# A change to a kernel

A Trainium2 kernel in raw Bass. Each change is traced through the code before it is run; then its result is given, and at the end why.

## The inputs

From the reference program:

~~~python
D_MODEL = 2048
BATCH = 1
SEQ = 256
DEPTH = 2
MIX = D_MODEL
D_MLA = MIX // 2
D_CONV = MIX - D_MLA
N_HEADS = 8
NOPE_DIM = 128
ROPE_DIM = 64
V_DIM = D_MLA // N_HEADS
QK_DIM = NOPE_DIM + ROPE_DIM
Q_LORA = 512
KV_LORA = 256
ROPE_THETA = 10000.0
Q_BLOCK = 128
CONV_K = 31
IN_COLS = Q_LORA + KV_LORA + ROPE_DIM + D_MLA + 2 * D_CONV + D_CONV
EPS = 1e-6
DEPTH_2 = 1
GRID_W = 64
D_MIX = D_MODEL
NH_A = 4
DH_A = D_MIX // 2 // NH_A
W_A = NH_A * DH_A
NH_B = 8
DH_B = (D_MIX - W_A) // NH_B
W_B = NH_B * DH_B
CHUNK = 64
WIN_ROWS_MAX = 8
WIN_COLS = 16
D_FF = ((8 * D_MODEL // 3 + 255) // 256) * 256
CONV_W = 3
N_MOD = 6
N_GATES = 4 * NH_A
IN_SIZES = (W_A, W_A, W_A, W_A, N_GATES, W_B, W_B, W_B)
IN_COLS_2 = sum(IN_SIZES)
IN_SPLITS = tuple(int(s) for s in np.cumsum(IN_SIZES)[:-1])
_drawn_inputs = setup_inputs
def setup_inputs(seed=0):
    out = dict(first_inputs(seed))
    for name, value in second_inputs(seed + 1).items():
        if name != "x":
            out[name + "_2"] = value
    return out
def setup_inputs(seed=0):
    import zlib
    import numpy as np
    out = dict(_drawn_inputs(seed))
    spreads = {}
    factors = {'ada_b': 2.794,
     'q_lat_g': 8.0,
     'kv_lat_g': 3.987,
     'q_norm_g': 8.0,
     'k_norm_g': 8.0,
     'glu_b': 8.0,
     'dw_b': 5.653,
     'conv_ln_g': 3.042,
     'conv_ln_b': 8.0,
     'b_pw': 5.612,
     'g_norm1_2': 8.0,
     'g_head_a_2': 45.2,
     'rpb_2': 8.0,
     'g_norm2_2': 8.0,
     'conv_b_2': 23.698,
     'g_final_2': 8.595}
    for name, (base, spread) in spreads.items():
        noise = np.random.default_rng([zlib.crc32(name.encode()), seed]).standard_normal(out[name].shape)
        drawn = base * np.exp(spread * noise) if base else spread * noise
        out[name] = __import__('jax').numpy.asarray(drawn.astype(out[name].dtype))
    for name, factor in factors.items():
        out[name] = (out[name] * factor).astype(out[name].dtype)
    return out
~~~

## The kernel

This version passes the check below. Parts that the changes do not touch are left out, as marked.

~~~python
from contextlib import ExitStack
import math
import concourse.bass as bass
from concourse import mybir
F32 = mybir.dt.float32
F32R = mybir.dt.float32r
I32 = mybir.dt.int32
ALU = mybir.AluOpType
ACT = mybir.ActivationFunctionType
AX_X = mybir.AxisListType.X
P = 128
T = 256
TT = T // P
DM = 2048
KT = DM // P
LAYERS = 2
NH = 8
# ... lines 18 to 20 left out
DC = 1024
CT = DC // P
TAPS = 31
NHA, DHA = 4, 256
DFF = 5632
FT = DFF // P
GRID = 64
ROWS = T // GRID
# ... lines 29 to 31 left out
CB = 256
UK = 4
UNIT = UK * CB
WB = 512
RAW, PARTS = 8, 4
GROUP = 2048
AC = 1024
CB2 = GROUP // AC
AU = DM * CB2 // P
AC_T = AC // P
ASLOTS = 4
# ... lines 43 to 49 stand in the diff
STAGES = NH + 5
GAP_MOD = {1: 4, 2: 7, 3: 10}
GAP_FIRST = 6
ZEROED_EARLY = (2,)
ZEROED_POOL = (5, 11)
# ... lines 55 to 62 left out
class Product:
    def __init__(self, name, weights, blocks, cols, units, body, kind, hi, lo, col, ada=None, early=False, last_early=False):
        self.name, self.weights, self.blocks, self.cols = name, weights, blocks, cols
        self.native, self.unsplit = lo is None, 0
        self.units, self.body, self.kind, self.hi, self.lo = units, body, kind, hi, lo
        self.col, self.ada = col, ada
# ... lines 69 to 74 left out
def program(nc, a, out):
    ctx = ExitStack()
    base = -(-nc.sbuf_base // 32) * 32
    with ctx:
        def at(name, kb, shape, dt=F32):
            return nc.alloc_sbuf_tensor_at(name, shape, dt, offset=base + int(kb * 1024))
# ... lines 81 to 88 left out
        h_hi = at("h_hi", 80, [P, KT, T], F32R)
        h_lo = at("h_lo", 96, [P, KT, T], F32R)
# ... lines 91 to 95 left out
        m_hi = at("m_hi", 96, [P, CT, T], F32R)
        m_lo = at("m_lo", 104, [P, CT, T], F32R)
        ident = at("ident", 112, [P, P])
# ... lines 99 to 125 left out
        dwT = at("dwT", W0 + 29, [P, LAYERS, CT, TAPS])
# ... lines 127 to 131 left out
        gate, cgate = mixsrc[:, 0:CT, :], mixsrc[:, CT:KT, :]
# ... lines 133 to 138 left out
        UW = TAPS - 1 + T
        u_pad = at("u_pad", W1 + 16, [P, CT, UW])
# ... lines 141 to 144 left out
        W2 = W1 + 16 + CT * UW * 4 / 1024
# ... lines 146 to 155 left out
        ln_sq = at("ln_sq", W2 + 12, [P, CT, T])
        sig = at("sig", W2 + 24, [P, 2, T])
        conv = at("conv", W2 + 24, [P, CT, T])
        wrap = at("wrap", W2 + 24, [P, 2, TT, HALF])
        B1 = W0 + 28
        lower = at("lower", W0 + 26, [P, TT, T])
        scr2 = at("scr2", B1, [P, KT, T])
        qaT = at("qaT", B1, [P, CT, T])
        qbT = at("qbT", B1 + 8, [P, NH, T])
        kbT = at("kbT", B1 + 16, [P, NH, T])
        vb_tok = at("vb_tok", B1 + 24, [P, TT, DC])
        bias = at("bias", B1 + 32, [P, 2, NH, ROWS, GRID])
        logit2 = at("logit2", B1 + 48, [P, HEADS_AHEAD, TT, T])
        probT2 = at("probT2", B1 + 56, [P, 2, TT, T])
        zrow = at("zrow", B1 + 60, [P, P])
        hA = at("hA", B1 + 16, [P, CT, T])
        kaT = at("kaT", B1 + 24, [P, CT, T])
        va_tok = at("va_tok", B1 + 32, [P, TT, DC])
# ... lines 174 to 190 stand in the diff
        wts = at("wts", 103, [P, 2, TT, T])
        den = at("den", 107, [P, 2, T])
        htmp = at("htmp", 109, [P, 2, T])
        G_hi = at("G_hi", W0, [P, FT, T], F32R)
        G_lo = at("G_lo", W0 + 44, [P, FT, T], F32R)
# ... lines 196 to 203 left out
        bankS, bankT, bankO = bank("bankS"), bank("bankT"), bank("bankO")
        ring3 = [bankS, bankT, bankO]
# ... lines 206 to 258 left out
        o_read = sem("o_read")
# ... lines 260 to 267 left out
        rows_ready = sem("rows_ready")
        soft_ready = sem("soft_ready")
        rows_done = sem("rows_done")
# ... lines 271 to 283 left out
        gate_bias_loaded = sem("gate_bias_loaded")
# ... lines 285 to 296 left out
        full = [(k, UK) for k in range(0, KT, UK)]
        prods = []
        def product(*args, **kw):
            g = Product(*args, **kw)
            if prods:
                g.u0 = prods[-1].u0 + prods[-1].blocks * len(prods[-1].units)
                g.b0 = prods[-1].b0 + prods[-1].blocks
                g.unsplit = prods[-1].unsplit + prods[-1].native * prods[-1].blocks * len(prods[-1].units)
            prods.append(g)
            return g
        def plain(start):
            return lambda i, k, B: start + (i * B + k) * CB
        O_ROPE, O_GATE = QLORA + KVLORA, QLORA + KVLORA + ROPE
        O_U, O_CG = O_GATE + DC, O_GATE + 3 * DC
        G = {}
        for l in range(LAYERS):
            wi = a["w_in"][l]
            G["lat", l] = product("lat", wi, 3, CB, full, 3, "a", h_hi, h_lo, plain(0), ada=(2 + 3 * l, 0, 1))
            G["krope", l] = product("krope", wi, 1, ROPE, full, 1, "s", h_hi, h_lo, plain(O_ROPE), ada=(2 + 3 * l, 12, 1))
            G["ua", l] = product("ua", wi, 4, CB, full, 2, "a", h_hi, h_lo,
                                 lambda i, k, B: O_U + i * CB + (1 - k) * DC, ada=(2 + 3 * l, 16, 1))
            G["ub", l] = product("ub", wi, 4, CB, full, 2, "a", h_hi, h_lo,
                                 lambda i, k, B: O_U + 2 * CB + i * CB + (1 - k) * DC, ada=(3 + 3 * l, 0, 1))
            G["gate", l] = product("gate", wi, 4, CB, full, 4, "a", h_hi, h_lo, plain(O_GATE))
            G["cgate", l] = product("cgate", wi, 4, CB, full, 4, "a", h_full, None, plain(O_CG))
            G["kv", l] = product("kv", a["w_kv_up"][l], 8, CB, [(0, 2)], 8, "b", lat[:, 4:6, :], None, plain(0))
            G["q", l] = product("q", a["w_q_up"][l], 4, 2 * QK, [(0, 2), (2, 2)], 4, "b",
                                lat[:, 0:4, :], None, lambda i, k, B: (i * B + k) * 2 * QK,
                                ada=(3 + 3 * l, 16, 1))
            G["pw", l] = product("pw", a["w_pw"][l], 4, CB, full[0:2], 4, "a", conv, None, plain(0),
                                 ada=(3 + 3 * l, 24, 1))
            G["outca", l] = product("outca", a["w_out"][l, DC:2 * DC], 4, CB, full[0:2], 4, "a", cgate, None, plain(0),
                                    ada=(4 + 3 * l, 0, 2))
            G["outcb", l] = product("outcb", a["w_out"][l, DC:2 * DC], 4, CB, full[0:2], 4, "a", cgate, None, plain(DM // 2),
                                    ada=(4 + 3 * l, 16, 2))
            G["outm", l] = product("outm", a["w_out"][l, 0:DC], 8, CB, full[0:2], 4, "a", m_hi, m_lo, plain(0), last_early=True)
        w2 = a["w_in_2"][0]
        O_KA, O_VA, O_OA, O_G = DC, 2 * DC, 3 * DC, 4 * DC
        O_QB = O_G + 4 * NHA
        G["qb"] = product("qb", w2, 4, CB, full, 2, "a", h_hi, h_lo, plain(O_QB))
# ... lines 337 to 346 stand in the diff
                             plain(0), last_early=True)
        G["upa"] = product("upa", a["w_up_2"][0], 2 * UP_FIRST, CB, full, 2, "a", h_hi, h_lo,
                           lambda i, k, B: i * CB + (1 - k) * DFF, ada=(11, 0, 0.5), early=True)
        G["upb"] = product("upb", a["w_up_2"][0], FT - 2 * UP_FIRST, CB, full, 2, "a", h_hi, h_lo,
                           lambda i, k, B: UP_FIRST * CB + i * CB + (1 - k) * DFF, early=True)
        G["down"] = product("down", a["w_down_2"][0], DM // WB, WB, [(k, 2) for k in range(0, FT, 2)], DM // WB, "b",
                            G_hi, G_lo, lambda i, k, B: (i * B + k) * WB)
        after = {id(g): n for g, n in zip(prods, prods[1:] + [None])}
        PA, PB, PC = 236, 348, 476
# ... lines 356 to 367 left out
        uses += [u for h in range(NHA) for u in (f"den{h}_0", f"den{h}_1", f"hA{h}")]
        uses += ["norm3", "mod11"]
        USE = {n: i for i, n in enumerate(uses)}
# ... lines 371 to 375 left out
        X_TR, PAR_TR, KR_TR, QK_TR, Y_TR = 0, 8, [11, 28], [12, 29], 45
# ... lines 377 to 393 left out
        def rows_of(n):
            w, grp, _ = groups[n]
            return w[:, grp * GROUP:(grp + 1) * GROUP].rearrange("(k j) (c n) -> k c j n", j=AU, c=CB2)
        def none(i, k):
            pass
        def bodies(e, g, step):
# ... lines 400 to 407 left out
        def ahead(e, g, prep, finish, beside=None):
# ... lines 409 to 433 left out
        def wait_out(e, g):
            for p in range(2):
                e.wait_ge(g_free[p], 2 * ((g.b0 + g.blocks + 1 - p) // 2))
# ... lines 437 to 445 left out
        def tile_of(t, i, k, q, B, first=0):
            return t[:, bass.ds(i * (2 * B) + (2 * k + q + first), 1), :].rearrange("p a b -> p (a b)")
        def col_of(t, i, k, q, B, first):
            return t[:, bass.ds(i * (2 * B) + (2 * k + q + first), 1)]
        def units_beside(before, u, units):
            if before is None:
                return range(0)
            g, _, k = before
# ... lines 454 to 466 left out
        def _(sp):
# ... lines 468 to 474 left out
            def load(g, i, k, before=None, _=None, __=None):
                if g is G["upa"] and before[0] is not g:
                    sp.wait_ge(hA_ready, NHA)
                for u, (k0, nk) in enumerate(g.units):
# ... lines 479 to 483 left out
                    dst = w_raw[:, fixed % RAW, 0:nk * g.cols].rearrange("p (k n) -> p k n", k=nk)
                    sp.dma_start(dst, src).then_inc(w_loaded[fixed % RAW], 16)
# ... lines 486 to 506 left out
        def _(pool):
            steps = [0]
            def link(ins):
                steps[0] += 1
                ins.then_inc(pool_step, 1)
                pool.wait_ge(pool_step, steps[0])
            pool.memset(ident[:], 0.0).then_inc(ident_zero, 1)
            pool.wait_ge(ident_zero, 1)
            pool.affine_select(out=ident[:], in_=ident[:], compare_op=ALU.not_equal, fill=1.0, base=0,
# ... lines 516 to 546 left out
            for r in range(ROWS):
                g0 = GRID * (r % 2)
                for h in range(NH):
                    src = bass.AP(rpb_pad.tensor, (h * (2 * WIN_ROWS - 1) + WIN_ROWS - 1 - r) * PAD,
                                  [[1, GRID], [PAD, ROWS], [1, GRID]])
                    pool.dma_start(bias[g0:g0 + GRID, r // 2, h], src).then_inc(bias_loaded, 16)
            pool.wait_ge(bias_loaded, 16 * ROWS * NH)
            every = bias[:].rearrange("p t h r c -> p (t h r) c")
            nv, near, outer = 2 * NH * ROWS, WIN_COLS // 2, GRID - WIN_COLS
            for g0 in range(0, P, GRID):
                left = every[g0:g0 + GRID, :, 0:outer]
                link(pool.affine_select(out=left, in_=left, compare_op=ALU.is_ge, fill=FAR,
                                        base=near - (GRID - 1), pattern=[[0, nv], [1, outer]],
                                        channel_multiplier=1))
                right = every[g0:g0 + GRID, :, WIN_COLS:GRID]
                ins = pool.affine_select(out=right, in_=right, compare_op=ALU.is_ge, fill=FAR,
# ... lines 563 to 569 stand in the diff
            pool.dma_start(g_bias[:], a["b_gates_2"][0].rearrange("(k r) -> r k", r=NHA),
                           allow_slow_non_contiguous=True).then_inc(gate_bias_loaded, 16)
            pool.memset(one_row[:], 1.0).then_inc(sel_done, 1)
            pool.wait_ge(gap_summed, 3)
            pool.memset(acc_of(GAP_MOD[3] + 1)[:], 0.0).then_inc(ada_zeroed, 1)
# ... lines 575 to 582 left out
        def _(act):
            steps = [0]
            def link(ins):
                steps[0] += 1
                ins.then_inc(act_step, 1)
                act.wait_ge(act_step, steps[0])
            for n, v in enumerate((a["c"], a["c_2"])):
# ... lines 590 to 594 left out
            for s, vs in enumerate(par_sources):
# ... lines 596 to 600 left out
            for l in range(LAYERS):
                act.dma_start(dw_rows[:, l, :], a["dw_w"][l]).then_inc(const_loaded, 16)
                for s, v in enumerate((a["q_norm_g"], a["k_norm_g"])):
# ... lines 604 to 607 left out
            def tr_copy(n, dst, gain=1.0):
                act.wait_ge(tr_ready, n + 1)
                sz = 1
                for d in dst.shape[1:]:
                    sz *= d
                src = ring3[n % 3][0:dst.shape[0], 0:sz]
                if len(dst.shape) == 3:
                    src = src.rearrange("p (a b) -> p a b", b=dst.shape[2])
                act.activation(dst, src, ACT.Copy, scale=gain).then_inc(tr_read, 1)
            def prep(g, i, k, before=None, beside=None, done=None):
                for u, (k0, nk) in enumerate(g.units):
# ... lines 619 to 621 left out
                    if not g.native:
# ... lines 623 to 626 left out
                        act.activation(w_hi[:, fixed % PARTS, 0:sz], w_raw[:, fixed % RAW, 0:sz],
                                       ACT.Copy).then_inc(w_hi_done, 1)
# ... lines 629 to 633 left out
            def halves(g, dst, func, bias_of=None, view=lambda x: x, beside=None):
                def finish(i, k):
                    wait_full(act, g, i, k)
                    for q in range(2):
                        kw = {} if bias_of is None else {"bias": bias_of(i, k, q)}
                        freed(act.activation(dst(i, k, q), view(half(g, k, q)), func, **kw), g, k)
                ahead(act, g, prep, finish, beside)
            def narrow(g, dst):
                def finish(i, k):
                    wait_full(act, g, i, k)
                    for q in range(2):
                        cols = slice(q * P, (q + 1) * P)
                        freed(act.activation(dst[:, cols], half(g, k, 0)[:, cols], ACT.Copy), g, k)
                ahead(act, g, prep, finish)
            def norm_root(r, buf):
# ... lines 649 to 653 left out
                act.activation(rstd[:, 0, :], stat[:, 0:T], ACT.Sqrt, scale=1.0 / DM,
                               bias=eps_t[:]).then_inc(stat_read, 1)
            def norm(r, buf, shift):
                if r:
                    norm_root(r, buf)
                if shift is not None:
                    for t in range(KT):
                        act.wait_ge(t_ready, KT * r + t + 1)
                        act.activation(h_hi[:, t, :], buf[:, t, :], ACT.Identity,
                                       bias=mod[:, shift, t:t + 1]).then_inc(h_hi_ready, 1)
# ... lines 664 to 672 left out
            def attention(at_, lg, pt):
                def stage(_, s):
# ... lines 675 to 684 left out
                    if 0 <= h < NH:
                        n = NH * at_ + h
                        act.wait_ge(pt_ready, n + 1)
                        act.activation(pt[:, n % 2], bankT[:].rearrange("p (t q) -> p t q", t=TT),
                                       ACT.Copy).then_inc(pt_out, 1)
                return stage
            def split_hi(src, hi):
                act.activation(hi, src, ACT.Copy).then_inc(mix_hi_done, 1)
# ... lines 693 to 702 left out
            for l in range(LAYERS):
# ... lines 704 to 716 left out
                def gate_of_u(i, k, g, l=l, p0=p0):
# ... lines 718 to 721 left out
                    for q in range(2):
                        ins = act.activation(sig[:, q, :], half(g, k, q), ACT.Sigmoid,
                                             bias=par[:, bass.ds(i * 2 + p0 + 78 + q + (4 if g is G["ub", l] else 0), 1)])
# ... lines 725 to 748 left out
                def qk_root(s):
                    act.activation(ss[:, s, :], ss[:, s, :], ACT.Sqrt, scale=1.0 / QK,
                                   bias=eps_t[:]).then_inc(qk_std, 1)
                def channel_norm(_, n, l=l, p0=p0):
                    if n == VAR_STEP + 1:
                        stat_wait(act, f"var{l}")
                        act.activation(rstd[:, 0, :], stat[:, 0:T], ACT.Sqrt, scale=1.0 / DC,
                                       bias=eps_t[:]).then_inc(stat_read, 1)
                    if n == VAR_STEP + 3:
                        for c in range(CT):
                            if c % 4 == 0:
                                act.wait_ge(ln_scaled, 2 * l + c // 4 + 1)
                            act.activation(conv[:, c, :], conv[:, c, :], ACT.Silu, scale=par[:, p0 + 94 + c:p0 + 95 + c],
                                           bias=par[:, p0 + 102 + c:p0 + 103 + c]).then_inc(un_ready, 1)
# ... lines 763 to 765 left out
                act.activation(k_tok[:, :, :, NOPE:QK], krope[:].unsqueeze(2).to_broadcast([P, TT, NH, ROPE]),
                               ACT.Copy).then_inc(k_rope_out, 1)
                g = G["q", l]
                def q_out(i, k, g=g, l=l):
# ... lines 770 to 772 left out
                    for q in range(2):
# ... lines 774 to 780 left out
                        freed(act.activation(q_tok[:, q, 2 * k:2 * k + 2, :], src.rearrange("p (h d) -> p h d", h=2),
                                             ACT.Copy), g, k)
# ... lines 783 to 785 left out
                ahead(act, G["pw", l], prep, none)
                for b in range(16):
                    dst = (qnT, knT, qrT, krT)[b // 4]
                    c = PQ + 2 * l + b // 4
                    tr_copy(QK_TR[l] + b, dst[0:(P, ROPE)[b // 8], 2 * (b % 4):2 * (b % 4) + 2, :],
                            par[:, c:c + 1] if b < 8 else 1.0)
                attend = attention(l, logit, probT)
                def attend_and_split(_, s, l=l, attend=attend):
                    attend(0, s)
                    if s >= STAGES:
                        act.wait_ge(o_read, NH * (l + 1))
                        j = 4 * (s - STAGES)
                        if j < CT:
                            split_hi(gate[:, j:j + 4, :], m_hi[:, j:j + 4, :])
                ahead(act, G["outca", l], prep, none, attend_and_split)
                ahead(act, G["outcb", l], prep, none, lambda _, s: attend_and_split(_, s + HALF_STEPS))
                squares(G["outm", l], l + 1)
            norm(2, scr2, 6)
            flip = lambda x: x.rearrange("p (r c) -> p r c", c=GRID)
            halves(G["qb"], lambda i, k, q: flip(tile_of(qbT, i, k, q, 2))[:, :, ::-1], ACT.Copy, view=flip)
            halves(G["kb"], lambda i, k, q: tile_of(kbT, i, k, q, 2), ACT.Copy)
            halves(G["vb"], lambda i, k, q: vb_tok[:, q, bass.ds(i * (2 * CB) + k * CB, CB)], ACT.Copy)
# ... lines 808 to 847 stand in the diff
            def head_root(h):
                stat_wait(act, f"hA{h}")
                act.activation(hstd[:, h % 2, :], stat[:, 0:T], ACT.Sqrt, scale=1.0 / DHA,
                               bias=eps_t[:]).then_inc(stat_read, 1)
            def head_high(h):
# ... lines 853 to 861 stand in the diff
                for q in range(2):
                    if k == 0:
                        wait_read(act, g, i, 0, q)
                        act.activation(glu[:, q, :], glu[:, q, :], ACT.Gelu,
                                       bias=par[:, bass.ds(i * 2 + 2 * i0 + PB + 40 + q, 1)]).then_inc(glu_out, 1)
                    else:
                        wait_read(act, g, i, 1, q)
                        act.activation(tile_of(G_hi, i, 0, q, 1, 2 * i0), glu[:, q, :], ACT.Copy).then_inc(G_hi_done, 1)
            ahead(act, G["upa"], prep, lambda i, k: glu_act(i, k, G["upa"], 0))
            ahead(act, G["upb"], prep, lambda i, k: glu_act(i, k, G["upb"], UP_FIRST))
            def rows_in(_, v):
# ... lines 873 to 883 left out
            act.activation(rsums[:, 0, :], sums[:, 0, :], ACT.Sqrt, scale=1.0 / DM, bias=eps_t[:]).then_inc(row_root, 1)
            act.wait_ge(row_scale, 1)
            for t in range(TT):
                act.activation(y_rows[:, t, 0:DM - WB], y_rows[:, t, 0:DM - WB], ACT.Copy,
                               scale=negmax[:, 0, t:t + 1]).then_inc(y_scaled, 1)
        @block.vector
        def _(dve):
            steps = [0]
            def link(ins):
                steps[0] += 1
                ins.then_inc(dve_step, 1)
                dve.wait_ge(dve_step, steps[0])
# ... lines 896 to 905 left out
            def mod_out(n):
                stat_wait(dve, f"mod{n}")
                b = groups[n][2]
                ins = dve.tensor_tensor(by_half(mod[:, n, :]), summed_halves(stat), by_half(par[:, b:b + KT]), ALU.add)
                ins.then_inc(stat_read, 1)
                dve.wait_ge(stat_read, USE[f"mod{n}"] + 1)
# ... lines 912 to 937 left out
            def through(g, finish=none, beside=None):
                if g.ada is not None and g.ada[1] == 0:
                    if g.ada[0] in ZEROED_POOL:
                        dve.wait_ge(ada_zeroed, g.ada[0] + 1)
                    elif g.ada[0] not in ZEROED_EARLY:
                        ada_zero(g.ada[0])
                ahead(dve, g, prep, finish, beside)
# ... lines 945 to 970 left out
            def attention(at_, lg, scale_of, mask_of, finish):
                def stage(_, s):
# ... lines 973 to 994 left out
                    if 0 <= h < NH:
                        dve.wait_ge(o_ready, NH * at_ + h + 1)
                        finish(h, bankO[:, 0:T]).then_inc(o_read, 1)
# ... lines 998 to 1032 left out
            dve.reduce_sum(halves_of, ident[:].rearrange("p (k c) -> p c k", c=CB2), AX_X).then_inc(halves_done, 1)
# ... lines 1034 to 1058 left out
            for l in range(LAYERS):
# ... lines 1060 to 1064 left out
                def value_of_u(i, k, g, l=l, p0=p0):
# ... lines 1066 to 1070 left out
                    for q in range(2):
                        dst = u_pad[:, bass.ds(i * 2 + q + first, 1), TAPS - 1:UW].rearrange("p a b -> p (a b)")
# ... lines 1073 to 1084 left out
                def convolve(steps, l=l, p0=p0):
                    for n in steps:
                        pair, k = divmod(n, TAPS)
                        for c in range(2):
# ... lines 1089 to 1093 left out
                            else:
                                dve.wait_ge(conv_tap, CT * TAPS * l + 2 * (n - 1) + c + 1)
# ... lines 1096 to 1106 left out
                dve.wait_ge(conv_tap, CT * TAPS * (l + 1))
# ... lines 1108 to 1149 left out
                def channel_norm(_, n, l=l):
# ... lines 1151 to 1158 left out
                through(G["q", l], none, channel_norm)
# ... lines 1160 to 1172 left out
                through(g, pw_out)
# ... lines 1174 to 1177 left out
                def attend_and_split(_, s, attend=attend):
                    attend(0, s)
                    j = 4 * (s - STAGES - 1)
                    if 0 <= j < CT:
                        split_lo(gate[:, j:j + 4, :], m_hi[:, j:j + 4, :], m_lo[:, j:j + 4, :])
                through(G["outca", l], residual(G["outca", l], 3 * l + 2), attend_and_split)
                through(G["outcb", l], residual(G["outcb", l], 3 * l + 2, DM // 2 // P),
                        lambda _, s: attend_and_split(_, s + HALF_STEPS))
                mod_out(3 * l + 3)
                through(G["outm", l], residual(G["outm", l], 3 * l + 2, r=l + 1), squares_before_last(G["outm", l], l + 1))
            norm(2, scr2, PA + 96, 7, 6)
            through(G["qb"])
            through(G["kb"])
            through(G["vb"])
            wait_out(dve, G["vb"])
            dve.wait_ge(bias_masked, 2)
            flip = lambda x: x.rearrange("p (r c) -> p r c", c=GRID)
            attend = attention(2, logit2, lambda h: [(slice(0, TT), P ** -0.5)], lambda h: bias[:, :, h].rearrange("p t r c -> p t (r c)"),
                               lambda h, o: dve.tensor_copy(flip(qbT[:, h, :])[:, :, ::-1], flip(o)))
            def attend_and_sum(_, s, attend=attend):
                attend(_, s)
# ... lines 1199 to 1209 stand in the diff
                dve.wait_ge(soft_ready, 1)
                dve.wait_ge(sel_done, 1)
                link(dve.scalar_tensor_tensor(out=f_row[:], in0=f_row[:], scalar=0.0, in1=l_row[:],
                                              op0=ALU.min, op1=ALU.subtract))
                for d in range(2):
                    ins = dve.tensor_tensor_scan(way[d](b_row[:, d, :]), one_row[:], way[d](f_row[:, d, :]), 0.0,
                                                 ALU.mult, ALU.add)
                link(ins)
                link(dve.tensor_tensor(i_row[:], i_row[:], b_row[:], ALU.subtract))
                for d in range(2):
                    ins = dve.tensor_tensor_scan(way[d](m_row[:, d, 0, :]), one_row[:], way[d](i_row[:, d, :]), -3e38,
                                                 ALU.mult, ALU.max)
                link(ins)
                link(dve.tensor_tensor(m_row[:, :, 1, :], m_row[:, :, 0, :], b_row[:], ALU.add))
                dve.tensor_scalar(m_row[:, :, 0, :], m_row[:, :, 0, :], -1.0, None, ALU.mult).then_inc(rows_done, 1)
            def head_decay(n):
                dve.wait_ge(row_bcast, n + 1)
                dve.tensor_tensor(decay[:, n % 2], bankT[:, 0:T].unsqueeze(1).to_broadcast([P, TT, T]),
                                  (lower, causal)[n % 2][:], ALU.add).then_inc(decay_in, 1)
            def head_weights(n):
                d = n % 2
                dve.wait_ge(decay_done, n + 1)
                dve.scalar_tensor_tensor(out=wts[:, d], in0=pairT(bankS[:]), scalar=DHA ** -0.5, in1=decay[:, d],
                                         op0=ALU.mult, op1=ALU.mult).then_inc(wts_ready, 1)
            def head_output(n):
                h, d = divmod(n, 2)
                stat_wait(dve, f"den{h}_{d}")
# ... lines 1237 to 1239 left out
                dve.wait_ge(stat_read, USE[f"den{h}_{d}"] + 1)
                link(dve.reciprocal(den[:, d, :], den[:, d, :]))
                dve.wait_ge(num_ready, n + 1)
                inv = den[:, d:d + 1, :].to_broadcast([P, 2, T])
                dst = hA[:, 2 * h:2 * h + 2, :] if d == 0 else htmp[:]
                dve.tensor_tensor(dst, pairT(bankO[:]), inv, ALU.mult).then_inc(num_read, 1)
                dve.wait_ge(num_read, n + 1)
                if d:
# ... lines 1248 to 1256 stand in the diff
                            head_output(2 * h - 2)
                            head_output(2 * h - 1)
                        if h < NHA:
                            head_decay(2 * h)
                        if h >= 3:
                            head_low(h - 3)
                        if h >= 2:
                            head_norm(h - 2)
                    elif h < NHA and step == 1:
                        head_decay(2 * h + 1)
# ... lines 1267 to 1272 stand in the diff
                for c in (2 * h, 2 * h + 1):
                    ins = dve.scalar_tensor_tensor(out=hA[:, c, :], in0=hA[:, c, :], scalar=par[:, PB + c:PB + c + 1],
                                                   in1=hstd[:, h % 2, :], op0=ALU.mult, op1=ALU.mult)
                link(ins)
                dve.tensor_tensor(hA[:, 2 * h:2 * h + 2, :], hA[:, 2 * h:2 * h + 2, :], oaT[:, 2 * h:2 * h + 2, :],
# ... lines 1278 to 1289 stand in the diff
                wait_full(dve, g, i, k)
                for q in range(2):
                    if k == 0:
                        src, acc = half(g, k, q), glu[:, q, :]
                        w = [par[:, bass.ds(i * 2 + 2 * i0 + first + q, 1)] for first in (PB + 84, PC, PC + FT)]
# ... lines 1295 to 1306 left out
                if k == 1:
                    for q in range(2):
                        dve.wait_ge(G_hi_done, i * 2 + (2 * i0 + q + 1))
                        dve.tensor_tensor(tile_of(G_lo, i, 0, q, 1, 2 * i0), glu[:, q, :],
                                          tile_of(G_hi, i, 0, q, 1, 2 * i0).bitcast(F32), ALU.subtract).then_inc(G_ready, 1)
                    dve.wait_ge(G_ready, i * 2 + (2 * i0 + 2))
            through(G["upa"], lambda i, k: glu_dve(i, k, G["upa"], 0))
            mod_out(11)
            through(G["upb"], lambda i, k: glu_dve(i, k, G["upb"], UP_FIRST))
# ... lines 1316 to 1333 left out
            through(G["down"], row_residual)
# ... lines 1335 to 1346 left out
        def _(pe):
            def multiply(g, beside=None, ready=None, by_tile=False):
                def step(i, k):
                    b = g.b0 + k
                    if b >= 2:
                        pe.wait_ge(g_free[b % 2], i * g.body + 2 * (b // 2))
                    for u, (k0, nk) in enumerate(g.units):
                        n, fixed = g.unit(i, k, u)
                        tiles = by_tile and k == 0
                        if ready is not None and k == 0 and not by_tile:
                            pe.wait_ge(ready[0], ready[1](k0 + nk))
                        if g.native:
                            wait_loaded(pe, g, i, k, u)
                            slots = [w_raw[:, fixed % RAW]]
                        else:
                            pe.wait_ge(w_split, n + 1 - g.unsplit)
                            slots = [w_hi[:, fixed % PARTS], w_lo[:, fixed % PARTS]]
                        ws = [w[:, 0:nk * g.cols].rearrange("p (k n) -> p k n", k=nk) for w in slots]
                        qs, ts = range(1 if g.kind == "s" else 2), range(nk)
                        order = [(q, t) for t in ts for q in qs] if tiles else [(q, t) for q in qs for t in ts]
                        for q, t in order:
                            if tiles and q == 0:
                                pe.wait_ge(ready[0], ready[1](k0 + t + 1))
                            kt = k0 + t
                            if g.kind == "s":
                                pick = lambda w, x: (w[:, t, :], x[:, kt, :])
                            elif g.kind == "a":
                                pick = lambda w, x: (w[:, t, q * P:(q + 1) * P], x[:, kt, :])
                            else:
                                pick = lambda w, x: (x[:, kt, q * P:(q + 1) * P], w[:, t, :])
                            parts = [(ws[0], g.hi)] if g.native else [(ws[0], g.hi), (ws[0], g.lo), (ws[1], g.hi)]
                            for j, (w, x) in enumerate(parts):
                                left, right = pick(w, x)
                                last = pe.matmul(half(g, k, q), left, right, start=(kt == 0 and j == 0),
                                                 stop=(u == len(g.units) - 1 and t == nk - 1 and j == len(parts) - 1))
                        last.then_inc(w_used, 1)
                        if beside is not None:
                            beside(i, k * len(g.units) + u)
                bodies(pe, g, step)
# ... lines 1386 to 1430 left out
            def attention(at_, scores, v_of, lg, pt, skip=False):
                def stage(_, s):
# ... lines 1433 to 1437 left out
                    if 0 <= h < NH:
                        n = NH * at_ + h
                        pe.wait_ge(pt_out, n + 1)
                        if h:
                            pe.wait_ge(o_read, n)
# ... lines 1443 to 1462 left out
            for b in range(8):
                dst = tr_bank(X_TR + b)
# ... lines 1465 to 1471 left out
            for b, ss_ in enumerate(((0, 1, 2), (3, 4))):
                dst = tr_bank(PAR_TR + b)
# ... lines 1474 to 1479 left out
            dst = tr_bank(PAR_TR + 2)
# ... lines 1481 to 1489 left out
            for l in range(LAYERS):
# ... lines 1491 to 1496 left out
                dst = tr_bank(KR_TR[l])
# ... lines 1498 to 1510 left out
                def mean(pair, l=l):
                    if pair == 0:
                        stat_write(pe, f"mean{l}")
                    pe.wait_ge(conv_tap, CT * TAPS * l + 2 * TAPS * (pair + 1))
                    for c in (2 * pair, 2 * pair + 1):
                        last = pe.matmul(stat[:, 0:T], ones[:], conv[:, c, :], start=(c == 0), stop=(c == CT - 1))
                    if pair == CT // 2 - 1:
                        last.then_inc(stat_ready, 1)
                multiply(G["cgate", l], lambda _, n: mean(MEAN_STEPS.index(n)) if n in MEAN_STEPS else None)
                pe.wait_ge(lat_ready, l + 1)
                multiply(G["kv", l])
                def variance(_, n):
                    if n == LAST_MEAN_STEP:
                        mean(CT // 2 - 1)
                    if n == VAR_STEP:
                        pe.wait_ge(ln_squared, l + 1)
                        summed(f"var{l}", [ln_sq[:, c, :] for c in range(CT)])
                multiply(G["q", l], variance)
                multiply(G["pw", l], ready=(un_ready, lambda t: CT * l + t))
                wait_out(pe, G["q", l])
                for b in range(16):
                    if b in (4, 8):
                        pe.wait_ge(qk_ready, 2 * l + b // 4)
                    dst = tr_bank(QK_TR[l] + b)
                    c0, c1 = ((0, NOPE), (NOPE, QK))[b // 8]
                    for j in range(2):
                        for t in range(TT):
                            last = pe.transpose(dst[0:c1 - c0, j * T + t * P:j * T + (t + 1) * P],
                                                (q_tok, k_tok)[b // 4 % 2][:, t, 2 * (b % 4) + j, c0:c1], ident[:])
                    last.then_inc(tr_ready, 1)
                pe.wait_ge(tr_read, QK_TR[l] + 16)
                def scores(h):
                    for t in range(TT):
                        keys = (t + 1) * P
                        o = bankS[:, t * T:t * T + keys]
# ... lines 1546 to 1552 left out
                multiply(G["outca", l], attend)
                reduce_mod(3 * l + 3)
                multiply(G["outcb", l], lambda _, s: attend(_, s + HALF_STEPS))
                multiply(G["outm", l], ready=(mix_ready, lambda t: 2 * l + t // 4))
            norm(2)
            multiply(G["qb"], ready=(h_ready, lambda t: KT * 2 + t), by_tile=True)
            multiply(G["kb"])
            multiply(G["vb"])
            wait_out(pe, G["vb"])
            def scores2(h):
                for t in range(TT):
                    last = pe.matmul(bankS[:, t * T:(t + 1) * T], qbT[:, h, t * P:(t + 1) * P], kbT[:, h, :],
                                     start=True, stop=True)
                return last
            attend = attention(2, scores2, lambda h, kt: vb_tok[:, kt, h * P:(h + 1) * P], logit2, probT2)
            def attend_and_sum(_, s, attend=attend):
                attend(_, s)
# ... lines 1570 to 1592 stand in the diff
                    for d in range(2):
                        for t in range(TT):
                            j = (d * TT + t) * NHA
# ... lines 1596 to 1602 stand in the diff
                    if h:
                        pe.wait_ge(wts_ready, 2 * h)
                    for t in range(TT):
                        for j in range(2):
                            last = pe.matmul(bankS[:, t * T:(t + 1) * T], kaT[:, 2 * h + j, t * P:(t + 1) * P],
                                             qaT[:, 2 * h + j, :], start=(j == 0), stop=(j == 1))
                if step < 2:
                    n = 2 * h + step
                    if n:
                        pe.wait_ge(decay_done, n)
                    pe.matmul(bankT[:], sel[:, h, :], m_row[:, step].rearrange("p a t -> p (a t)"),
                              start=True, stop=True).then_inc(row_bcast, 1)
                    if step == 1 and h:
                        head_sum(h - 1)
                else:
                    for d in range(2):
                        n = 2 * h + d
                        pe.wait_ge(wts_ready, n + 1)
                        summed(f"den{h}_{d}", [wts[:, d, t, :] for t in range(TT)])
                        if n:
                            pe.wait_ge(num_read, n)
                        for j in range(2):
                            for t in range(TT):
                                c = h * DHA + j * P
# ... lines 1627 to 1636 stand in the diff
            reduce_mod(11)
            multiply(G["upb"])
            pe.wait_ge(G_ready, FT)
            def rows_out(_, v):
                b = v - len(G["down"].units) - ROWS_FIRST
                if 0 <= b < 8:
                    dst = tr_bank(Y_TR + b)
                    for j in range(4):
                        kt = 4 * (b % 4) + j
                        last = pe.transpose(dst[:, j * P:(j + 1) * P], xT[:, kt, (b // 4) * P:(b // 4 + 1) * P], ident[:])
                    last.then_inc(tr_ready, 1)
            multiply(G["down"], rows_out)
# ... lines 1649 to 1652 left out
def kernel(**inputs):
# ... lines 1654 to 1659 left out
    a = {n[3:]: nc.dram_tensor(n, v.shape, mybir.dt.from_np(v.dtype), kind="ExternalInput").ap()
         for n, v in arrays.items()}
    out = nc.dram_tensor("out_0", (1, T, DM), F32, kind="ExternalOutput").ap()
# ... lines 1663 to 1665 left out
~~~

## The check

Each version is built for the chip and then run in the instruction-level simulator with its race detector on. The run must end, and the outputs must be finite and agree with the reference within bounds. A version can fail by a data race, a semaphore race, a deadlock, NaN or inf, wrong values, a read of memory that it has not written, or a refusal by the build. The simulator fills memory that was never written with NaN and refuses most reads of bytes that still belong to an earlier tile. The race detector takes semaphore waits and drains, with what follows from them, as order. Queue order serves between TensorE's matmuls and transposes, except in the row-tile case below; on another engine it does not order a compute instruction's write after an earlier compute instruction's read, whatever the distance. It also counts as data races, when nothing orders them, two engines on one PSUM bank and 32-partition quadrant, reads included; two matmuls from different row tiles of one tiling mode into one bank and quadrant; and two Pool instructions in which different Q7 cores both read or both write the same 16 partitions, the cores being counted from each operand's start partition. A wait on an engine's compute instruction covers its earlier compute instructions. Most reads of SBUF or PSUM bytes last written under another tensor's name are refused, padding included.

## Change 1, to the kernel above

~~~diff
--- before.py
+++ after.py
@@ -43,7 +43,7 @@
 FSLOTS = 8
 PAD = 2 * GRID - 1
 HEADS_AHEAD = 4
-MLSTM_FIRST = 3
+ROWS_STEP = 3
 MEAN_STEPS = (2, 8, 13)
 LAST_MEAN_STEP = 1
 VAR_STEP = 3
@@ -174,17 +174,17 @@
         oaT = at("oaT", B1 + 40, [P, CT, T])
         hA_sq = at("hA_sq", B1 + 48, [P, 2, T])
         hstd = at("hstd", B1 + 50, [P, 2, T])
-        hA_hi = at("hA_hi", B1 + 52, [P, CT, T], F32R)
+        hA_hi = at("hA_hi", B1 + 24, [P, CT, T], F32R)
         hA_lo = at("hA_lo", B1 + 16, [P, CT, T], F32R)
-        g_T = at("g_T", 111, [4 * NHA, T])
-        g_bias = at("g_bias", 80.25, [NHA, 4])
-        i_row = at("i_row", 81, [NHA, 2, T])
-        f_row = at("f_row", 83, [NHA, 2, T])
-        l_row = at("l_row", 85, [NHA, 2, T])
-        b_row = at("b_row", 87, [NHA, 2, T])
-        one_row = at("one_row", 89, [NHA, T])
-        m_row = at("m_row", 90, [NHA, 2, 2, T])
-        sel = at("sel", 94, [NHA, NHA, P])
+        g_T = at("g_T", B1 + 40, [4 * NHA, T])
+        f_row = at("f_row", B1 + 41, [NHA, 2, T])
+        l_row = at("l_row", B1 + 43, [NHA, 2, T])
+        b_row = at("b_row", B1 + 45, [NHA, 2, T])
+        one_row = at("one_row", B1 + 47, [NHA, T])
+        g_bias = at("g_bias", B1 + 48, [NHA, 4])
+        m_row = at("m_row", B1 + 52, [NHA, 2, 2, T])
+        i_row = at("i_row", B1 + 56, [NHA, 2, T])
+        sel = at("sel", B1 + 58, [NHA, NHA, P])
         a_col = at("a_col", 96, [P, 2, TT, NHA])
         decay = at("decay", 97, [P, 2, TT, T])
         floor_ = at("floor", 101, [P, 2, T])
@@ -337,10 +337,10 @@
         G["kb"] = product("kb", w2, 4, CB, full, 2, "a", h_hi, h_lo, plain(O_QB + DC), ada=(8, 0, 1))
         G["vb"] = product("vb", w2, 4, CB, full, 2, "b", h_hi, h_lo, plain(O_QB + 2 * DC), ada=(8, 16, 1))
         G["qa"] = product("qa", w2, 4, CB, full, 4, "a", h_hi, h_lo, plain(0))
+        G["mg"] = product("mg", w2, 1, 4 * NHA, full, 1, "s", h_hi, h_lo, plain(O_G))
         G["ka"] = product("ka", w2, 4, CB, full, 2, "a", h_hi, h_lo, plain(O_KA), ada=(9, 0, 1))
         G["va"] = product("va", w2, 4, CB, full, 2, "b", h_hi, h_lo, plain(O_VA), ada=(9, 16, 1))
         G["oa"] = product("oa", w2, 4, CB, full, 2, "a", h_hi, h_lo, plain(O_OA), ada=(10, 0, 1))
-        G["mg"] = product("mg", w2, 1, 4 * NHA, full, 1, "s", h_hi, h_lo, plain(O_G))
         G["out2b"] = product("out2b", a["w_out_2"][0, DC:2 * DC], 8, CB, full[0:2], 8, "a", qbT, None, plain(0),
                              ada=(10, 16, 1))
         G["out2a"] = product("out2a", a["w_out_2"][0, 0:DC], 8, CB, full[0:2], 4, "a", hA_hi, hA_lo,
@@ -563,7 +563,7 @@
                                         base=(GRID - 1) + near - 1 - WIN_COLS,
                                         pattern=[[0, nv], [-1, outer]], channel_multiplier=-1)
                 ins.then_inc(bias_masked, 1)
-            wait_out(pool, G["mg"])
+            pool.wait_ge(o_read, NH * 3)
             link(pool.memset(sel[:], 0.0))
             link(pool.affine_select(out=sel[:], in_=sel[:], compare_op=ALU.not_equal, fill=1.0, base=0,
                                     pattern=[[-1, NHA], [0, P]], channel_multiplier=1))
@@ -808,40 +808,45 @@
             attend = attention(2, logit2, probT2)
             halves(G["qa"], lambda i, k, q: tile_of(qaT, i, k, q, 4), ACT.Copy, beside=attend)
             act.wait_ge(o_read, NH * 3)
-            halves(G["ka"], lambda i, k, q: tile_of(kaT, i, k, q, 2), ACT.Copy)
+            narrow(G["mg"], g_T)
+            def gate_inputs(_, s):
+                if s != ROWS_STEP:
+                    return
+                act.wait_ge(rows_ready, 1)
+                act.wait_ge(gate_bias_loaded, 16)
+                for d in range(2):
+                    act.activation(i_row[:, d, :], bankT[0:NHA, d * T:(d + 1) * T], ACT.Identity,
+                                   bias=g_bias[:, 2 * d:2 * d + 1])
+                    ins = act.activation(f_row[:, d, :], bankS[0:NHA, d * T:(d + 1) * T], ACT.Identity,
+                                         bias=g_bias[:, 2 * d + 1:2 * d + 2])
+                link(ins)
+                link(act.activation(l_row[:], f_row[:], ACT.Abs))
+                link(act.activation(l_row[:], l_row[:], ACT.Exp, scale=-1.0))
+                act.activation(l_row[:], l_row[:], ACT.Ln, bias=1.0).then_inc(soft_ready, 1)
+            halves(G["ka"], lambda i, k, q: tile_of(kaT, i, k, q, 2), ACT.Copy, beside=gate_inputs)
             halves(G["va"], lambda i, k, q: va_tok[:, q, bass.ds(i * (2 * CB) + k * CB, CB)], ACT.Copy)
+            act.wait_ge(rows_done, 1)
             halves(G["oa"], lambda i, k, q: tile_of(oaT, i, k, q, 2), ACT.Sigmoid)
-            narrow(G["mg"], g_T)
             def mlstm(_, s):
                 if s == 0:
-                    act.wait_ge(rows_ready, 1)
-                    act.wait_ge(gate_bias_loaded, 16)
-                    for d in range(2):
-                        act.activation(i_row[:, d, :], bankT[0:NHA, d * T:(d + 1) * T], ACT.Identity,
-                                       bias=g_bias[:, 2 * d:2 * d + 1])
-                        ins = act.activation(f_row[:, d, :], bankS[0:NHA, d * T:(d + 1) * T], ACT.Identity,
-                                             bias=g_bias[:, 2 * d + 1:2 * d + 2])
-                    link(ins)
-                    link(act.activation(l_row[:], f_row[:], ACT.Abs))
-                    link(act.activation(l_row[:], l_row[:], ACT.Exp, scale=-1.0))
-                    act.activation(l_row[:], l_row[:], ACT.Ln, bias=1.0).then_inc(soft_ready, 1)
-                elif s == MLSTM_FIRST:
                     stat_wait(act, "cols")
                     act.activation(a_col[:].rearrange("p d t h -> p (d t h)"), stat[:, 0:4 * NHA], ACT.Copy).then_inc(stat_read, 1)
                     act.wait_ge(stat_read, USE["cols"] + 1)
-                h, d = divmod(s - MLSTM_FIRST, 3)
+                h, d = divmod(s, 3)
                 if 0 <= h < NHA and d < 2:
                     n = 2 * h + d
                     act.wait_ge(decay_in, n + 1)
                     for t in range(TT):
                         act.activation(decay[:, d, t, :], decay[:, d, t, :], ACT.Exp, bias=a_col[:, d, t, h:h + 1])
                     act.activation(floor_[:, d, :], bankT[:, T:2 * T], ACT.Exp, scale=-1.0).then_inc(decay_done, 1)
-                if d == 0 and h >= 1:
+                if d == 0 and 1 <= h <= NHA:
                     head_square(h - 1)
-                if d == 1 and h >= 1:
+                if d == 1 and 1 <= h <= NHA:
                     head_root(h - 1)
-                if d == 1 and h >= 2:
+                if d == 1 and 2 <= h <= NHA:
                     head_high(h - 2)
+                if s == 3 * NHA + 3:
+                    head_high(NHA - 1)
             def head_square(h):
                 act.wait_ge(hA_done, h + 1)
                 act.activation(hA_sq[:], hA[:, 2 * h:2 * h + 2, :], ACT.Square).then_inc(hA_squared, 1)
@@ -853,9 +858,6 @@
                 act.wait_ge(hA_ready, h + 1)
                 split_hi(hA[:, 2 * h:2 * h + 2, :], hA_hi[:, 2 * h:2 * h + 2, :])
             ahead(act, G["out2b"], prep, none, mlstm)
-            head_high(NHA - 2)
-            head_root(NHA - 1)
-            head_high(NHA - 1)
             squares(G["out2a"], 3)
             norm(3, scr2, 9)
             def glu_act(i, k, g, i0):
@@ -1199,11 +1201,6 @@
                 if s == MOD_STEP + 1:
                     mod_out(8)
             through(G["qa"], none, attend_and_sum)
-            through(G["ka"])
-            through(G["va"])
-            through(G["oa"])
-            through(G["mg"])
-            mod_out(9)
             way = [lambda r: r, lambda r: r[:, ::-1]]
             pairT = lambda x: x.rearrange("p (s t) -> p s t", s=TT)
             def gate_rows():
@@ -1248,9 +1245,7 @@
                     dve.tensor_tensor(hA[:, 2 * h:2 * h + 2, :], hA[:, 2 * h:2 * h + 2, :], htmp[:], ALU.add).then_inc(hA_done, 1)
                     dve.wait_ge(hA_done, h + 1)
             def mlstm(_, s):
-                if s == 1:
-                    gate_rows()
-                h, step = divmod(s - MLSTM_FIRST, 3)
+                h, step = divmod(s, 3)
                 if 0 <= h <= NHA:
                     if step == 0:
                         if h:
@@ -1267,6 +1262,11 @@
                         head_weights(2 * h)
                     elif h < NHA:
                         head_weights(2 * h + 1)
+                    elif step == 2:
+                        head_low(NHA - 2)
+                        head_norm(NHA - 1)
+                if s == 3 * NHA + 3:
+                    head_low(NHA - 1)
             def head_norm(h):
                 dve.wait_ge(stat_read, USE[f"hA{h}"] + 1)
                 link(dve.reciprocal(hstd[:, h % 2, :], hstd[:, h % 2, :]))
@@ -1278,12 +1278,13 @@
                                   ALU.mult).then_inc(hA_ready, 1)
             def head_low(h):
                 split_lo(hA[:, 2 * h:2 * h + 2, :], hA_hi[:, 2 * h:2 * h + 2, :], hA_lo[:, 2 * h:2 * h + 2, :])
+            through(G["mg"])
+            through(G["ka"], none, lambda _, s: gate_rows() if s == ROWS_STEP + 1 else None)
+            through(G["va"])
+            through(G["oa"])
+            mod_out(9)
             dve.wait_ge(mask_done, 2)
-            wait_out(dve, G["mg"])
             through(G["out2b"], residual(G["out2b"], 8), mlstm)
-            head_low(NHA - 2)
-            head_norm(NHA - 1)
-            head_low(NHA - 1)
             through(G["out2a"], residual(G["out2a"], 8, r=3), squares_before_last(G["out2a"], 3))
             norm(3, scr2, PB + 8, 10, 9)
             def glu_dve(i, k, g, i0):
@@ -1570,23 +1571,27 @@
                 if s == MOD_STEP:
                     reduce_mod(8)
             multiply(G["qa"], attend_and_sum)
-            multiply(G["ka"])
+            multiply(G["mg"])
+            def gate_inputs(_, s):
+                if s != ROWS_STEP:
+                    return
+                wait_out(pe, G["mg"])
+                pe.wait_ge(o_read, NH * 3)
+                for kind, dst in enumerate((bankT, bankS)):
+                    for d in range(2):
+                        c = 2 * NHA * d + NHA * kind
+                        last = pe.matmul(dst[0:NHA, d * T:(d + 1) * T], ident[0:4 * NHA, c:c + NHA], g_T[:],
+                                         start=True, stop=True)
+                last.then_inc(rows_ready, 1)
+            multiply(G["ka"], gate_inputs)
             multiply(G["va"])
             multiply(G["oa"])
-            multiply(G["mg"])
             reduce_mod(9)
             def head_sum(h):
                 pe.wait_ge(hA_squared, h + 1)
                 summed(f"hA{h}", [hA_sq[:, j, :] for j in range(2)])
             def mlstm(_, s):
                 if s == 0:
-                    for kind, dst in enumerate((bankT, bankS)):
-                        for d in range(2):
-                            c = 2 * NHA * d + NHA * kind
-                            last = pe.matmul(dst[0:NHA, d * T:(d + 1) * T], ident[0:4 * NHA, c:c + NHA], g_T[:],
-                                             start=True, stop=True)
-                    last.then_inc(rows_ready, 1)
-                elif s == MLSTM_FIRST:
                     pe.wait_ge(rows_done, 1)
                     pe.wait_ge(sel_done, 1)
                     stat_write(pe, "cols")
@@ -1596,7 +1601,9 @@
                             last = pe.matmul(stat[:, j:j + NHA], i_row[:, d, t * P:(t + 1) * P], ident[0:NHA, 0:NHA],
                                              start=True, stop=True)
                     last.then_inc(stat_ready, 1)
-                h, step = divmod(s - MLSTM_FIRST, 3)
+                h, step = divmod(s, 3)
+                if h == NHA and step == 1:
+                    head_sum(NHA - 1)
                 if not 0 <= h < NHA:
                     return
                 if step == 0:
@@ -1627,10 +1634,7 @@
                                 last = pe.matmul(bankO[:, j * T:(j + 1) * T], va_tok[:, t, c:c + P], wts[:, d, t, :],
                                                  start=(t == 0), stop=(t == TT - 1))
                         last.then_inc(num_ready, 1)
-            wait_out(pe, G["mg"])
-            pe.wait_ge(o_read, NH * 3)
             multiply(G["out2b"], mlstm)
-            head_sum(NHA - 1)
             multiply(G["out2a"], ready=(mix_ready, lambda t: 2 * LAYERS + t // 2))
             norm(3)
             multiply(G["upa"], ready=(h_ready, lambda t: KT * 3 + t), by_tile=True)
~~~

### Trace

1. The hunks in order.
 - MLSTM_FIRST goes and ROWS_STEP = 3 arrives.
 - hA_hi moves to B1+24. g_T, f_row, l_row, b_row and one_row move to B1+40..48, g_bias to B1+48, m_row to B1+52, i_row to B1+56, sel to B1+58.
 - Product mg moves between qa and ka.
 - Pool waits `o_read, NH * 3` instead of wait_out of mg.
 - ACT: narrow of mg follows qa, gate_inputs runs beside ka, there is a rows_done wait before oa, and mlstm starts at s = 0 and takes in the tail.
 - DVE: gate_rows runs beside ka, mlstm starts at s = 0 with the tail inside, and wait_out of mg goes.
 - PE: the gate row matmuls into bankT and bankS run beside ka, with wait_out and o_read moved there. head_sum(3) moves into mlstm.

2. Product numbering. Each layer has 3+1+4+4+4+4+8+4+4+4+4+8 = 52 blocks, so qb starts at 104, qa at 116, mg at 120 and ka at 121. wait_out of mg asks g_free[0] >= 2*(122//2) = 122 and g_free[1] >= 2*(121//2) = 120. Even blocks 0..120 number 61 and odd blocks 60, at two releases each, so both match. For ka, k = 0 is b = 121 and waits g_free[1] >= 120; k = 1 is b = 122 and waits g_free[0] >= 122. Each trip adds body = 2, one block of each parity. The odd start closes. out2b still starts at 133.

3. Placement. qaT occupies 0..8, qbT 8..16, hA 16..24, kaT 24..32, va_tok 32..40 and oaT 40..48, all from B1. bias is 2*8*4*64*4 bytes = 16 KiB at 32..48, logit2 is 48..56 and probT2 56..60. m_row is 4 KiB at 52..56, i_row 56..58 and sel 58..60. None of the new rows overlap each other. Is the old attention data dead? ACT, Pool and PE wait o_read 24. That increment is on DVE after o_ready 24, which follows the PE's probT2 reads and the earlier transposes of logit2; DVE's bias reads precede it. The first writes close.

4. Does oaT overwrite live rows? ACT waits `rows_done, 1` before oa. One execution of gate_rows puts rows_done on its last instruction, after all f_row, l_row, b_row and one_row reads. g_T was read by PE before rows_ready, which leads through soft_ready to rows_done. For one execution this is ordered.

5. Is hA_hi over kaT safe? head_high(h-2) writes tiles 2(h-2) and 2(h-2)+1 at step 1 of head h. PE read those kaT tiles for head h-2, and wts_ready, num_ready and hA_ready follow from them. head_high(0) at s = 7 touches tiles 0 and 1, while PE still reads only tiles 4 and up. The last, head_high(3), is at s = 15 and follows all scores. This closes.

6. The removed wait_out before out2b. decay at 97 and a_col at 96 lie in h_lo. DVE writes decay after `row_bcast, n + 1`, whose PE matmul is issued after all of oa. ACT writes a_col after stat "cols", also a later PE instruction. A wait on an engine's compute instruction covers its earlier compute instructions, so the h_lo reads are covered.

7. The shifted tail. At h = 4, step 0, DVE runs outputs 6 and 7, low(1) and norm(2). Step 1 has PE head_sum(3) and ACT root(3) and high(2). Step 2 has DVE low(2) and norm(3). s = 15 has high(3) and low(3). PE's head_sum(3) waits hA_squared 4, which ACT gives at s = 12. The chain is acyclic, and out2b offers s = 0..15 (8 blocks, 2 units). mix order hi before lo holds.

8. How many times does the ka callback run? ka is declared with 4 blocks, `full` (4 units) and body 2. PE calls `beside(i, k * len(g.units) + u)`. In one trip k is 0..1 and u is 0..3, so s is 0..7. The destination `tile_of(kaT, i, k, q, 2)` is tile i*4 + 2k + q, and the eight tiles need i = 0 and i = 1. So s = 3 occurs in trip 0 and again in trip 1. gate_inputs(_, s) ignores i and tests only `s != ROWS_STEP`. The products with printed step callbacks on PE (cgate, q, outca, outcb, qa, out2b, down) have body equal to blocks, so there s occurs once; ka does not. The lines of bodies and ahead are left out, but the PE call and the tile arithmetic are printed.

9. Second trip, PE. Its `wait_out` (122, 120) and `o_read` 24 are already met. It writes bankT[0:4] and bankS[0:4] again and raises rows_ready to 2. Nothing in the callback waits for soft_ready or for an ACT read.

10. Second trip, ACT, if its callback follows the same trips. `act.wait_ge(rows_ready, 1)` has been met since trip 0, so ACT may read bankT and bankS while PE's second matmuls write them. Could g_free or weight waits order it? Those do not order this ACT read behind PE's second rows_ready. ACT reaches the callback by its own preparation work, which runs ahead of PE. This is an unordered write and read of one bank and quadrant.

11. Second trip, DVE. `soft_ready, 1` is already met, so that wait does not order DVE's rewrite of f_row as min(f, 0) - l behind ACT writing f_row and l_row again. The callback itself likewise has no wait on DVE's first in-place i_row and scans before ACT's second i_row write. `rows_done, 1` before oa is met by trip 0, so that wait does not order trip 1's reads of one_row, f_row and b_row before oaT writes.

12. Could the repeat block instead? All waits involved are wait_ge with totals that only grow, so none that trip 0 has met can block in trip 1. Recomputing from g_T and g_bias would give the same finite values if ordered, so values are not the first symptom.

13. Forecast: placement, numbering and the mlstm tail hold. The gate row work runs twice beside ka while its handshakes count one execution, so unordered PSUM accesses are expected to be met first. The remaining doubt is the unprinted bodies and ahead.

Verdict before the run: it fails with a data race (chance of passing: 17 in 100).

### Result

The version failed with a data race.

~~~text
PsumBankConflict: PSUM bank conflict (core 0): Activation READ(bankT) and the earlier PE WRITE(bankT) both use PSUM bank 6, partitions 0-31, and nothing orders them: the earlier instruction is PE instruction #6939 and engine Activation is only synchronized with PE instructions through #6937.
Prior Instruction I-15514 :  PE Matmult out=[dt.float32@bankT_set+256:[[512, 4], [1, 256]]] in=[dt.float32@g_T_135_set:[[256, 16], [1, 256]], dt.float32@ident_62_set+8:[[128, 16], [1, 4]]] start_tensor_calc=True stop_tensor_calc=True tile_size=(32, 32) tile_position=(0, 0) 
Current Instruction I-4027 : ACT Activation wait:S[gate_bias_loaded]>=16 out=[dt.float32@i_row_142_set:[[512, 4], [1, 256]]] in=[dt.float32@bankT_set:[[512, 4], [1, 256]], dt.float32@g_bias_140_set:[[4, 4], [1, 1]], 1, 0] func=ActivationFunctionType.Identity 
~~~

## Trying a fix

Steps 8 and 10 found it: `gate_inputs` recurs in `ka`'s second trip, so PE #6939 writes bankT+256 while Activation, ordered only through #6937, has `rows_ready, 1` already met. One trip, with `ka` given body 4, makes every handshake and `link` count right on all engines.

~~~diff
--- before.py
+++ after.py
@@ -339,5 +339,5 @@
         G["qa"] = product("qa", w2, 4, CB, full, 4, "a", h_hi, h_lo, plain(0))
         G["mg"] = product("mg", w2, 1, 4 * NHA, full, 1, "s", h_hi, h_lo, plain(O_G))
-        G["ka"] = product("ka", w2, 4, CB, full, 2, "a", h_hi, h_lo, plain(O_KA), ada=(9, 0, 1))
+        G["ka"] = product("ka", w2, 4, CB, full, 4, "a", h_hi, h_lo, plain(O_KA), ada=(9, 0, 1))
         G["va"] = product("va", w2, 4, CB, full, 2, "b", h_hi, h_lo, plain(O_VA), ada=(9, 16, 1))
         G["oa"] = product("oa", w2, 4, CB, full, 2, "a", h_hi, h_lo, plain(O_OA), ada=(10, 0, 1))
@@ -824,5 +824,5 @@
                 link(act.activation(l_row[:], l_row[:], ACT.Exp, scale=-1.0))
                 act.activation(l_row[:], l_row[:], ACT.Ln, bias=1.0).then_inc(soft_ready, 1)
-            halves(G["ka"], lambda i, k, q: tile_of(kaT, i, k, q, 2), ACT.Copy, beside=gate_inputs)
+            halves(G["ka"], lambda i, k, q: tile_of(kaT, i, k, q, 4), ACT.Copy, beside=gate_inputs)
             halves(G["va"], lambda i, k, q: va_tok[:, q, bass.ds(i * (2 * CB) + k * CB, CB)], ACT.Copy)
             act.wait_ge(rows_done, 1)
~~~

With body 4 equal to 4 blocks, s runs 0..15 once, so steps 3 and 4 each occur once on PE, ACT and DVE. Block, unit and release totals stay the same, and `qa` and `outca` already pair body 4 with callbacks. The main risk is a later fault hidden so far, in the moved rows or the shifted tail; the unprinted `ahead` and `ada` pacing weigh less. Chance of passing: 80 in 100.

The patched version passed the check.

The run confirms that one trip of `ka` ends the reported race; the patched version was not run on a chip. It cures the fault and keeps the row work beside `ka`; only the two-trip form goes. The message names no trip, but the printed code settles it. The write at bankT+256 is the second of the four gate row matmuls, and only the fourth raises `rows_ready`. In the first trip `rows_ready, 1` would therefore cover that write, so #6939 belongs to the repeat. That "every handshake" is now right is more than one passing run shows, and for ACT and DVE it rests on the left-out `ahead`. In a single trip `i` is 0, since `kaT` has only eight tiles, so the `tile_of` hunk changes no index.

## Why change 1 failed

The deciding rule comes from the code: a wait for a fixed count that is already met orders nothing in a later execution, and the message adds that one bank and quadrant suffices, even at disjoint columns. Before the change the row work hung on `out2b`, whose 8 blocks equal its body 8, so its step came once. The Trainium skill's PSUM page says a TensorE write meeting a ScalarE read there raises `PSUM_COLLISION` and mostly returns wrong data.

The trace in hindsight. The forecast was right. Step 8 decided it and holds; step 10 named the colliding pair rightly. Step 10's "runs ahead of PE" rested on the left-out `ahead`. The message shows Activation ordered behind PE through #6937, just short of the write #6939, so ACT was not simply ahead; that nothing orders the pair stands. No SBUF race was reported. The patched version removes the repeat, and its pass leaves the placement, numbering and tail of steps 2 to 7 without a checker fault.

To carry over. When one-time work with fixed semaphore thresholds is hung on a step callback of another product, compare that product's body with its blocks: if body is smaller, the step number recurs in each trip, and from the second trip on those waits are already met. The repeat can then be ordered by thresholds that grow with the trip, or by other waits or an explicit drain.
